# A change to a kernel

A Trainium2 kernel in Tile for eight cores. Each change is traced through the code before it is run; then its result is given, and at the end why.

## The inputs

From the reference program:

~~~python
D_MODEL = 1024
BATCH = 1
SEQ = 512
DEPTH = 1
CHUNK = 64
ATT_HEADS = 8
ATT_KV_HEADS = 2
HEAD_DIM = 64
WINDOW = 128
WIN_CHUNKS = WINDOW // CHUNK
ATT_WIDTH = ATT_HEADS * HEAD_DIM
KV_WIDTH = ATT_KV_HEADS * HEAD_DIM
SSD_INNER = D_MODEL
SSD_HEAD_DIM = 64
SSD_HEADS = SSD_INNER // SSD_HEAD_DIM
SSD_GROUPS = 2
SSD_STATE = 64
CONV_WIDTH = 4
SSD_CONV_DIM = SSD_INNER + 2 * SSD_GROUPS * SSD_STATE
DT_MIN = 0.001
DT_MAX = 0.1
N_EXPERT_GROUPS = 4
EXPERTS_PER_GROUP = 8
N_EXPERTS = N_EXPERT_GROUPS * EXPERTS_PER_GROUP
TOP_K_INNER = 2
D_FF_EXPERT = 256
PLE_DIM = 256
LN_EPS = 1e-5
RMS_EPS = 1e-5
DN_ALPHA = (2 * DEPTH) ** 0.25
DN_BETA = (8 * DEPTH) ** -0.25
NEG_INF = -1e30
IN_PROJ_DIM = ATT_WIDTH + 2 * KV_WIDTH + SSD_INNER + SSD_CONV_DIM + SSD_HEADS + 2 * D_MODEL
kernel_name = 'hybrid_swa_ssd_hmoe_deepnorm'
~~~

The reference program's inputs, by name, type and shape, before any split over the cores:

~~~text
x: bfloat16 [1, 512, 1024]
p: bfloat16 [1, 1, 512, 256]
ln0_w: bfloat16 [1024]
ln0_b: bfloat16 [1024]
w_in: bfloat16 [1, 1024, 5136]
b_gate: bfloat16 [1, 2, 1024]
conv_w: bfloat16 [1, 4, 1280]
conv_b: bfloat16 [1, 1280]
dt_bias: bfloat16 [1, 16]
a_log: bfloat16 [1, 16]
d_skip: bfloat16 [1, 16]
ssd_norm_w: bfloat16 [1, 1024]
sinks: bfloat16 [1, 8]
w_out_attn: bfloat16 [1, 512, 1024]
w_out_ssd: bfloat16 [1, 1024, 1024]
w_out: bfloat16 [1, 1024, 1024]
ln1_w: bfloat16 [1, 1024]
ln1_b: bfloat16 [1, 1024]
w_router_group: bfloat16 [1, 1024, 4]
b_router_group: bfloat16 [1, 4]
w_router_expert: bfloat16 [1, 1024, 32]
b_router_expert: bfloat16 [1, 32]
w_exp_gate: bfloat16 [1, 4, 8, 1024, 256]
w_exp_up: bfloat16 [1, 4, 8, 1024, 256]
w_exp_down: bfloat16 [1, 4, 8, 256, 1024]
w_ple: bfloat16 [1, 256, 1024]
w_ple_gate: bfloat16 [1, 1024, 1024]
b_ple_gate: bfloat16 [1, 1024]
ln2_w: bfloat16 [1, 1024]
ln2_b: bfloat16 [1, 1024]
~~~

## The kernel

This version passes the check below. Parts that the changes do not touch are left out, as marked.

~~~python
import numpy as np
import ml_dtypes
from concourse import mybir
import concourse.bass as bass
BF = mybir.dt.bfloat16
F32 = mybir.dt.float32
AF = mybir.ActivationFunctionType
OP = mybir.AluOpType
AX = mybir.AxisListType
C8 = ("core_a", "core_b", "hbm")
GROUPS = [list(range(8))]
ALPHA = 2.0 ** 0.25
NEG = -1e30
CAP = 64
CAP2 = 32
PIECES = {(0, 1): 2, (0, 3): 2, (1, 1): 2, (1, 2): 1, (1, 3): 1}
def input_shard_spec():
    exp = (None, ("core_a", "core_b"), "hbm", None, None)
    return {
        "p": (None, None, C8, None),
        "b_gate": (None, None, C8),
        "dt_bias": (None, C8),
# ... lines 23 to 31 left out
    ident = np.eye(128, dtype=np.float32)
# ... lines 33 to 52 left out
def kernel(tc, ins, outs):
    E = mybir.EngineType
    with tc.manual_schedule(engines={E.Activation, E.PE, E.DVE, E.SP}):
        _body(tc, ins, outs)
def _body(tc, ins, outs):
    nc = tc.nc
    pid = nc.partition_id()
    grp = nc.snap(pid // 4) if hasattr(nc, "snap") else pid // 4
    cb_np, cf_np, ab_np = _consts()
    cb_d = nc.inline_tensor(cb_np, name="c_bf")
    cf_d = nc.inline_tensor(cf_np, name="c_f32")
    ab_d = nc.inline_tensor(ab_np, name="c_ab")
    wpool_cm = tc.tile_pool(name="w", bufs=1)
    p1_cm = tc.tile_pool(name="ps1", bufs=1, space=bass.MemoryType.PSUM)
    pp_cm = tc.tile_pool(name="ps", bufs=7, space=bass.MemoryType.PSUM)
    with wpool_cm as W, pp_cm as PP, p1_cm as P1:
        def ps(name, shape=(128, 512), dt=F32):
            return PP.tile(list(shape), dt, tag="ps", name=name)
        def ps1(name, shape=(128, 512), dt=F32):
            return P1.tile(list(shape), dt, tag="ps1", name=name)
        share = {"rowv0": "pe", "rowv1": "pTs", "rowv2": "MM", "rowv3": "LL", "r2": "hT", "s3": "wp", "r3": "wa", "r4": "ws", "wed": "xx", "h2": "wg", "Pm": "MM", "PT": "LL", "xg": "sc",
                 "ysl": "rowm", "gs": "pe", "h1f": "pTs", "sg": "ho", "h1p": "dg", "sq": "qT", "yn": "kT",
                 "att": "xsT", "yw": "xdt", "s4": "sz", "pre": "thx", "s2": "thb", "h1b": "thz", "act": "Bt", "h1": "Gb", "ga": "rowm", "ex": "d1x",
                 "pu": "Ct", "h1c": "rsB", "gsc": "xp", "sgm": "zs"}
        def sb(name, shape, dt=BF):
            return W.tile(list(shape), dt, name=name, tag="t_" + share.get(name, name))
        xx = sb("xx", [128, 2, 4, 1024])
        x, xn = xx[:, 0], xx[:, 1]
        xv = ins["x"][0].rearrange("(b p) d -> p b d", p=128)
        cb = sb("cb", [128, cb_np.shape[1]])
# ... lines 83 to 86 left out
        srow = sb("srow", [1, 8])
        sd, ad, gd = nc.sync.dma_start, nc.scalar.dma_start, nc.gpsimd.dma_start
        rowv = lambda ap, k: ap.rearrange("(k p) -> k p", k=k)
        cw = ins["conv_w"][0]
        cbv = ins["conv_b"][0]
        ad(out=x[:, 0, :], in_=xv[:, 0, :])
        sd(out=cb[:, 0:128], in_=cb_d[:, 0:128])
        sd(out=x[:, 1, :], in_=xv[:, 1, :])
        ad(out=x[:, 2, :], in_=xv[:, 2, :])
        sd(out=va[0:8, :], in_=rowv(ins["ln0_w"][:], 8))
        sd(out=va[8:16, :], in_=rowv(ins["ln0_b"][:], 8))
        sd(out=x[:, 3, :], in_=xv[:, 3, :])
        nc.scalar.preload_act_table_set("natural_log_exp_and_others")
        sd(out=cb[:, 128:768], in_=cb_d[:, 128:768])
        sd(out=vr[0:4, :], in_=cw[:, bass.ds(pid * 128, 128)])
        sd(out=vr[4:8, :].rearrange("j (u c) -> j u c", u=2), in_=cw[:, 1024:1280].rearrange("j (u g c) -> j u g c", u=2, g=2)[:, :, bass.ds(grp, 1), :].squeeze(2))
        sd(out=srow[:, 0:2], in_=ins["dt_bias"][:, :])
        sd(out=srow[:, 2:4], in_=ins["a_log"][:, :])
        sd(out=srow[:, 4:6], in_=ins["d_skip"][:, :])
        sd(out=srow[:, 6:7], in_=ins["sinks"][:, :])
        rowvs = [sb("rowv%d" % j, [1, 1024]) for j in range(6)]
        rows = {}
        for j, nm in enumerate(("ln0_w", "ln0_b", "ln1_w", "ln1_b", "ln2_w", "ln2_b")):
            rows[nm] = sb("row_" + nm, [128, 512])
            if j < 4:
                sd(out=rowvs[j][:], in_=ins[nm][:].unsqueeze(0) if j < 2 else ins[nm][0:1, :])
        sd(out=vr[8:10, :], in_=ins["b_gate"][0])
        sd(out=vr[10:18, :], in_=rowv(ins["ssd_norm_w"][0], 8))
        sd(out=vr[18:26, :], in_=rowv(ins["ln1_w"][0], 8))
        sd(out=vr[26:34, :], in_=rowv(ins["ln1_b"][0], 8))
        sd(out=cbr[:, 0:128], in_=cbv[bass.ds(pid * 128, 128)].unsqueeze(0))
        sd(out=cbr[:, 128:256].rearrange("o (u c) -> o u c", u=2), in_=cbv[1024:1280].rearrange("(o u g c) -> o u g c", o=1, u=2, g=2)[:, :, bass.ds(grp, 1), :].squeeze(2))
        ident, uincl, ones_b = (cb[:, 128 * j:128 * (j + 1)] for j in range(3))
        ux = cb[:, 128:640]
        maskneg, ustr = cb[:, 640:768], cb[:, 768:896]
# ... lines 122 to 124 left out
        wi = ins["w_in"][0].rearrange("(k p) c -> p k c", p=128)
        wp = sb("wp", [128, 4, 8, 128])
        wx, wbc, wqk, wz = (wp[:, j] for j in range(4))
        wvd = sb("wvd", [128, 8, 66])
        wg = sb("wg", [128, 2, 8, 128])
        gd(out=wqk[:, :, 0:64], in_=wi[:, :, bass.ds(pid * 64, 64)])
        gd(out=wqk[:, :, 64:128], in_=wi[:, :, bass.ds(grp * 64 + 512, 64)])
        gd(out=wvd[:, :, 64:66], in_=wi[:, :, bass.ds(pid * 2 + 3072, 2)])
        gd(out=wvd[:, :, 0:64], in_=wi[:, :, bass.ds(grp * 64 + 640, 64)])
        gd(out=wx, in_=wi[:, :, bass.ds(pid * 128 + 1792, 128)])
        for u in range(2):
            gd(out=wbc[:, :, 64 * u:64 * u + 64], in_=wi[:, :, bass.ds(grp * 64 + 2816 + 128 * u, 64)])
        ab = sb("ab", [128, 258], F32)
        sd(out=ab[:], in_=ab_d[bass.ds(pid, 1)].squeeze(0))
        sd(out=cf[:], in_=cf_d[:, :])
        sd(out=cb[:, 768:], in_=cb_d[:, 768:])
        flight = []
        def big(out, in_, depth=3, after=None):
            i = nc.sync.dma_start(out=out, in_=in_)
            for j in ([flight[-depth]] if len(flight) >= depth else []) + ([after] if after is not None else []):
                tc.add_manual_dep(i.ins, j.ins.name, mybir.DependencyInfo(mybir.DependencyClass.Sync, mybir.DependencyReason.DATA), reason="bounded prefetch")
            flight.append(i)
# ... lines 147 to 149 left out
        wa = sb("wa", [128, 4, 1024])
        big(wa[:], ins["w_out_attn"][0].rearrange("(r p) c -> p r c", p=128))
        ws = sb("ws", [128, 8, 1024])
        wsv = ins["w_out_ssd"][0].rearrange("(r p) c -> p r c", p=128)
        for j in range(4):
            big(ws[:, 2 * j:2 * j + 2], wsv[:, 2 * j:2 * j + 2])
        wo = sb("wo", [128, 8, 1024])
        wov = ins["w_out"][0].rearrange("(r p) c -> p r c", p=128)
        for j in range(4):
            big(wo[:, 2 * j:2 * j + 2], wov[:, 2 * j:2 * j + 2])
        xo = sb("xo", [128, 512])
        for c in range(2):
            cs = slice(512 * c, 512 * c + 512)
            hs = slice(64 * c, 64 * c + 64)
            gd(out=xo[hs, :], in_=ins["x"][0][bass.ds(pid * 64, 64), cs])
        wrb = sb("wrb", [128, 8, 36])
        gd(out=wrb[:, :, 0:4], in_=ins["w_router_group"][0].rearrange("(k p) c -> p k c", p=128))
        gd(out=wrb[:, :, 4:36], in_=ins["w_router_expert"][0].rearrange("(k p) c -> p k c", p=128))
        rb = sb("rb", [1, 36])
        gd(out=rb[:, 0:4], in_=ins["b_router_group"][:, :])
        gd(out=rb[:, 4:36], in_=ins["b_router_expert"][:, :])
        for j, nm in ((4, "ln2_w"), (5, "ln2_b")):
            gd(out=rowvs[j][:], in_=ins[nm][0:1, :])
        brow = sb("brow", [1, 1024])
        gd(out=brow[:], in_=ins["b_ple_gate"][0:1, :])
        po = sb("po", [64, 256])
        gd(out=po[:], in_=ins["p"][0, 0])
        cn = sb("cn", [128, 8], F32)
        nc.vector.memset(cn[:, 0:1], 1e-5)
        nc.vector.memset(cn[:, 1:2], -0.5)
        one5 = sb("one5", [128, 512])
        nc.vector.memset(one5[:], 1.0)
        xp = sb("xp", [128, 2, 516])
        nc.vector.memset(xp[:, :, 0:3], 0.0)
        def warm(name, n, pool=ps1):
            pw_ = pool("warm" + name)
            for _ in range(n):
                nc.tensor.matmul(pw_[:], one5[:, 0:128], one5[:], start=True, stop=True)
        def spread(j, pool, n=0):
            pr_ = pool("prow_%d" % j)
            for _ in range(n):
                nc.tensor.matmul(pr_[:], one5[:, 0:128], one5[:], start=True, stop=True)
            for c in range(2):
                nc.tensor.matmul(pr_[64 * c:64 * c + 64, :], ones_b[0:1, 0:64], rowvs[j][:, 512 * c:512 * c + 512], start=True, stop=True, skip_group_check=True)
            return pr_
        def rstd_act(var_ap, out_ap, scale=1.0):
            nc.scalar.activation(out_ap, var_ap, AF.Ln, scale=scale, bias=cn[0:out_ap.shape[0], 0:1])
            nc.scalar.activation(out_ap, out_ap, AF.Exp, scale=-0.5)
        st0 = sb("st0", [128, 4, 2, 6], F32)
        mv0 = sb("mv0", [128, 4, 2], F32)
        rs0 = sb("rs0", [128, 4], F32)
        sa0 = sb("sa0", [128, 2], F32)
        hT = sb("hT", [128, 8, 512])
        vf = sb("vf", [128, 56], F32)
        def stats0(b):
            for c in range(2):
                nc.vector.bn_stats(st0[:, b, c, :], x[:, b, 512 * c:512 * c + 512])
            nc.vector.bn_aggr(mv0[:, b, :], st0[:, b].rearrange("p a c -> p (a c)"))
        warm("0", 8)
        pT = [ps("pT%d" % u, [128, 2, 512], BF) for u in range(4)]
        pva = ps1("pva", [128, 50], BF)
        def norm0(b):
            nc.vector.tensor_scalar(xn[:, b, :], x[:, b, :], mv0[:, b, 0:1], rs0[:, b:b + 1], OP.subtract, OP.mult)
        def trans0(b):
            for k in range(8):
                nc.tensor.transpose(pT[k // 2][:, k % 2, 128 * b:128 * b + 128], xn[:, b, 128 * k:128 * k + 128], ident)
        stats0(0)
        rstd_act(mv0[:, 0, 1:2], rs0[:, 0:1])
        nc.scalar.activation(xn[:, 2, :], x[:, 2, :], AF.Identity, accum_out=sa0[:, 0:1])
        stats0(1)
        norm0(0)
        rstd_act(mv0[:, 1, 1:2], rs0[:, 1:2])
        nc.scalar.activation(xn[:, 2, :], x[:, 2, :], AF.Square, accum_out=sa0[:, 1:2])
        nc.tensor.transpose(pva[:, 0:16], va[:], ident[0:16, 0:16])
        trans0(0)
        row_ps = {}
        for j, nm in enumerate(("ln0_w", "ln0_b")):
            row_ps[nm] = spread(j, ps)
        stats0(3)
        nc.vector.tensor_copy(vf[:, 0:16], pva[:, 0:16])
        rstd_act(mv0[:, 3, 1:2], rs0[:, 3:4])
        nc.vector.tensor_scalar(mv0[:, 2, :], sa0[:], 1.0 / 1024, None, OP.mult)
        nc.vector.scalar_tensor_tensor(sa0[:, 0:1], mv0[:, 2, 0:1], mv0[:, 2, 0:1], mv0[:, 2, 1:2], OP.mult, OP.subtract)
        nc.vector.tensor_scalar(mv0[:, 2, 1:2], sa0[:, 0:1], -1.0, 0.0, OP.mult, OP.max)
        rstd_act(mv0[:, 2, 1:2], rs0[:, 2:3])
        for nm in row_ps:
            nc.scalar.activation(rows[nm][:], row_ps[nm][:], AF.Copy)
        norm0(1)
        trans0(1)
        norm0(3)
        trans0(3)
        norm0(2)
        trans0(2)
        warm("1", 5, ps)
        for k in range(8):
            src = pT[k // 2][:, k % 2, :]
            if k in (0, 1, 6):
                nc.scalar.activation(hT[:, k, :], src, AF.Identity, scale=vf[:, k:k + 1], bias=vf[:, 8 + k:9 + k])
            else:
                nc.vector.tensor_scalar(hT[:, k, :], src, vf[:, k:k + 1], vf[:, 8 + k:9 + k], OP.mult, OP.add)
        nc.tensor.transpose(pva[:, 16:50], vr[:], ident[0:34, 0:34])
        nc.vector.tensor_copy(vf[:, 16:50], pva[:, 16:50])
        vfb = sb("vfb", [128, 16])
        nc.vector.tensor_copy(vfb[:], pva[:, 34:50])
        dg = sb("dg", [128, 2, 4, 128])
        for c in range(2):
            for j in range(4):
                nc.gpsimd.tensor_scalar(dg[:, c, j, :], ident, vf[:, 16 + 4 * c + j:17 + 4 * c + j], None, OP.mult)
        psr = ps1("psr", [128, 7])
        nc.tensor.matmul(psr[:], ones_b[0:1, :], srow[:, 0:7], start=True, stop=True)
        sv = sb("sv", [128, 8], F32)
        nc.vector.tensor_copy(sv[:, 0:2], psr[:, 0:2])
# ... lines 262 to 264 left out
        nc.vector.tensor_copy(sv[:, 6:7], psr[:, 6:7])
        def proj(name, w):
            pt = ps(name)
            for k in range(8):
                nc.tensor.matmul(pt[:], w[:, k, :], hT[:, k, :], start=(k == 0), stop=(k == 7))
            return pt
        pvd = ps("pvd", [128, 4, 66])
# ... lines 272 to 281 left out
        dAb = sb("dAb", [128, 2, 4, 2])
        nc.vector.tensor_tensor(d1[:], pvd[:, :, 64:66], sv[:, 0:2].unsqueeze(1).to_broadcast([128, 4, 2]), OP.add)
        nc.scalar.activation(d2[:], d1[:], AF.Abs)
        nc.scalar.activation(d3[:], d2[:], AF.Exp, scale=-1.0)
# ... lines 286 to 290 left out
        nc.vector.scalar_tensor_tensor(dtt[:], d1[:], 0.0, d2[:], OP.max, OP.add)
        nc.vector.scalar_tensor_tensor(dA[:], dtt[:], -1.0, sv[:, 2:4].unsqueeze(1).to_broadcast([128, 4, 2]), OP.mult, OP.mult)
        nc.vector.tensor_copy(dAb[:, 0], dA[:])
        nc.vector.tensor_tensor(dAb[:, 1], dA[:], dAb[:, 0], OP.subtract)
        qT = sb("qT", [64, 512])
        kT = sb("kT", [64, 512])
        nc.scalar.activation(qT[:], pqk[0:64, :], AF.Copy)
        nc.vector.tensor_copy(kT[:], pqk[64:128, :])
        px = proj("px", wx)
        nc.scalar.activation(xp[:, 0, 3:515], px[:], AF.Copy)
        for j, nm in ((2, "ln1_w"), (3, "ln1_b")):
            prb = spread(j, ps)
            nc.scalar.activation(rows[nm][:], prb[:], AF.Copy)
        pac = ps1("pac", [128, 4, 2])
        for i in range(2):
            nc.tensor.matmul(pac[:], uincl, dAb[:, i], start=(i == 0), stop=False, skip_group_check=True)
        for c in range(3):
            for i in range(2):
                nc.tensor.matmul(pac[:, c + 1:4, :], ones_b, dAb[:, i, c:c + 1, :].to_broadcast([128, 3 - c, 2]), start=False, stop=(c == 2 and i == 1), skip_group_check=True)
        nac = sb("nac", [128, 4, 2], F32)
        nc.vector.tensor_scalar(nac[:], pac[:], -1.0, None, OP.mult)
        prow = [ps("prow0"), ps("prow1")]
        rowm = sb("rowm", [128, 2, 4, 128], F32)
        LL = sb("LL", [128, 2, 1280])
        offs = [0, 512, 896, 1152]
        def prow_mm(h):
            for c in range(4):
                for i in range(2):
                    nc.tensor.matmul(prow[h][:, 128 * c:512], dAb[:, i, c, h:h + 1].to_broadcast([128, 128]), ux[:, 0:512 - 128 * c], start=(c == 0 and i == 0), stop=(c == 3 and i == 1), skip_group_check=True)
        def rowmask(h):
            nc.vector.tensor_tensor(rowm[:, h], prow[h][:].rearrange("p (b l) -> p b l", b=4), maskneg.unsqueeze(1).to_broadcast([128, 4, 128]), OP.add)
        def decay(h):
            for q in range(4):
                if q < 3:
                    nc.scalar.activation(LL[:, h, offs[q] + 128:offs[q] + 512 - 128 * q], prow[h][:, 128 * (q + 1):512], AF.Exp, bias=nac[:, q, h:h + 1])
                nc.scalar.activation(LL[:, h, offs[q]:offs[q] + 128], rowm[:, h, q, :], AF.Exp, bias=nac[:, q, h:h + 1])
        pair_n = []
        def pair_begin(src):
            st = sb("stp%d" % len(pair_n), [128, 12], F32)
            pair_n.append(1)
            nc.vector.bn_stats(st[:, 0:6], src)
            return st
        def pair_end(st, mv, pool=ps1):
            psw = pool("psw%d" % len(pair_n), [128, 6])
            pair_n.append(1)
            nc.tensor.matmul(psw[:], swapf, st[:, 0:6], start=True, stop=True)
            nc.vector.tensor_copy(st[:, 6:12], psw[:])
            nc.vector.bn_aggr(mv, st[:])
        def pair_stats(src, mv):
            pair_end(pair_begin(src), mv)
        mvo = sb("mvo", [128, 2], F32)
        rso = sb("rso", [128, 1], F32)
        ho = sb("ho", [128, 512], F32)
# ... lines 344 to 346 left out
        sc = sb("sc", [128, 4, 256], F32)
# ... lines 348 to 362 left out
        es = sb("es", [128, 4], F32)
# ... lines 364 to 371 left out
        def conv(name, c):
            pt = ps(name)
            for j in range(4):
                nc.tensor.matmul(pt[:], dg[:, c, j, :], xp[:, c, j:j + 512], start=(j == 0), stop=False)
            nc.tensor.matmul(pt[:], cbr[:, 128 * c:128 * c + 128], one5[0:1, :], start=False, stop=True)
            return pt
# ... lines 378 to 386 left out
        def pexp(i):
            nc.scalar.activation(pe[:, i, :], sc[:, i, :], AF.Exp, bias=nmx[:, i:i + 1], accum_out=sm[:, i:i + 1])
# ... lines 389 to 394 left out
        nc.vector.scalar_tensor_tensor(xsT[:], thx[:], 1.0, pcx[:], OP.add, OP.mult)
        st_o = pair_begin(xo[:])
        pxs = ps("pxs", [128, 4, 128], BF)
        for b in range(4):
            nc.tensor.transpose(pxs[:, b, :], xsT[:, 128 * b:128 * b + 128], ident)
        def half(pt, w, ks):
            for k in ks:
                nc.tensor.matmul(pt[:], w[:, k, :], hT[:, k, :], start=(k == 0), stop=(k == 7))
        pgt0 = ps("pgt0")
        half(pgt0, wg[:, 0], range(4))
        nc.vector.scalar_tensor_tensor(Bt[:], thb[0:64, :], 1.0, pcb[0:64, :], OP.add, OP.mult)
        nc.vector.scalar_tensor_tensor(Ct[:], thb[64:128, :], 1.0, pcb[64:128, :], OP.add, OP.mult)
        pg = [ps("pg0"), ps("pg1"), ps("pg2", [128, 256])]
        gap = [pg[0][:], pg[1][:, 0:384], pg[2][:], pg[1][:, 384:512]]
        for q in range(4):
            nc.tensor.matmul(gap[q], Bt[:, 128 * q:128 * q + 128], Ct[:, 128 * q:512], start=True, stop=True)
        half(pgt0, wg[:, 0], range(4, 8))
        pz = proj("pz", wz)
        xdt = sb("xdt", [128, 4, 2, 64])
        nc.vector.tensor_tensor(xdt[:], pxs[:].rearrange("p b (h e) -> p b h e", h=2), dts[:].unsqueeze(3).to_broadcast([128, 4, 2, 64]), OP.mult)
        nc.vector.tensor_tensor(sm[:], sm[:], es[:], OP.add)
        nc.vector.reciprocal(es[:], sm[:])
        for i in range(4):
            nc.gpsimd.tensor_scalar(pe[:, i, :], pe[:, i, :], es[:, i:i + 1], None, OP.mult)
        MM = sb("MM", [128, 2, 1280])
        Gb = sb("Gb", [128, 1280])
        for q in range(4):
            n = 512 - 128 * q
            nc.scalar.activation(Gb[:, offs[q]:offs[q] + n], gap[q], AF.Copy)
            nc.vector.tensor_tensor(MM[:, :, offs[q]:offs[q] + n], Gb[:, offs[q]:offs[q] + n].unsqueeze(1).to_broadcast([128, 2, n]), LL[:, :, offs[q]:offs[q] + n], OP.mult)
        sz = sb("sz", [128, 512])
        thz = sb("thz", [128, 512])
        s1g = [sb("s1g%d" % j, [128, 8, 64]) for j in range(2)]
        s1t = sb("s1t", [128, 8, 64])
        s1y = sb("s1y", [128, 8, 64])
        r1g = [sb("r1g%d" % j, [128, 8, 64]) for j in range(2)]
        r1t = sb("r1t", [128, 8, 64])
        r1y = sb("r1y", [128, 8, 64])
        st8 = lambda ap: ap.rearrange("p (s t) -> p s t", s=8)
        nc.scalar.activation(s1g[0][:], st8(pgt0[:]), AF.Tanh, scale=0.5, bias=hbg[:, 0:1])
        nc.scalar.activation(thz[:], pz[:], AF.Tanh, scale=0.5)
        nc.vector.scalar_tensor_tensor(sz[:], thz[:], 1.0, pz[:], OP.add, OP.mult)
        py = ps("py")
        nc.tensor.matmul(py[:], ddg[:], xsT[:], start=True, stop=False, skip_group_check=True)
        for q in range(4):
            n = 512 - 128 * q
            for h in range(2):
                nc.tensor.matmul(py[64 * h:64 * h + 64, 128 * q:512], xdt[:, q, h, :], MM[:, h, offs[q]:offs[q] + n], start=False, stop=(q == 3), skip_group_check=True)
        nc.scalar.preload_act_table_set("natural_log_exp_and_others")
        s1y_ready = nc.vector.tensor_tensor(s1y[:], st8(py[:]), st8(sz[:]), OP.mult)
        pair_end(st_o, mvo[:])
        pT2 = ps("pT2", [128, 8, 128], BF)
        for i in range(4):
            if i > 0:
                nc.tensor.transpose(pT2[:, 2 * i, :], pe[:, i, 0:128], ident)
            nc.tensor.transpose(pT2[:, 2 * i + 1, :], pe[:, i, 128:256], ident)
        pgt1 = ps("pgt1")
        half(pgt1, wg[:, 1], range(4))
        pTs = sb("pTs", [128, 8, 128])
        nc.scalar.activation(pTs[:, 1:8, :], pT2[:, 1:8, :], AF.Copy)
        pat = ps("pat")
        for i in range(4):
            if i > 0:
                nc.tensor.matmul(pat[:, 128 * i:128 * i + 128], v[:, i - 1].rearrange("p u d -> p (u d)"), pTs[:, 2 * i, :], start=True, stop=False)
            nc.tensor.matmul(pat[:, 128 * i:128 * i + 128], v[:, i].rearrange("p u d -> p (u d)"), pTs[:, 2 * i + 1, :], start=(i == 0), stop=True)
        half(pgt1, wg[:, 1], range(4, 8))
        nc.vector.tensor_copy(s1t[:], st8(pat[:]))
        nc.gpsimd.tensor_scalar(rso[:], mvo[:, 1:2], 1e-5, None, OP.add)
        nc.gpsimd.tensor_tensor(rso[:], rso[:], cn[:, 1:2], OP.pow)
        nc.vector.scalar_tensor_tensor(ho[:], xo[:], mvo[:, 0:1], rows["ln0_w"][:], OP.subtract, OP.mult)
        with tc.collective(replica_groups=GROUPS, shared_outs=[r1g[0][:], r1g[1][:], r1t[:], r1y[:]], sems=4) as cc:
            A2A = dict(rearrange="R p S f -> S p R f")
            tiles = ((r1y, s1y), (r1g[0], s1g[0]), (r1t, s1t), (r1g[1], s1g[1]))
            e1 = [cc.remote_dma_broadcast_einops(tiles[n][0][:], tiles[n][1][:], remote_sem=cc.sems[n], **A2A) for n in range(3)]
            for n in range(3):
                cc.wait_inc(cc.sems[n], e1[n], acquire=[tiles[n][0][:]])
            sq = sb("sq", [128, 8, 64])
            nc.scalar.activation(sq[:], r1y[:], AF.Square)
            yw = sb("yw", [128, 8, 64])
            nc.vector.tensor_tensor(yw[:], r1y[:], vf[:, 26:34].unsqueeze(2).to_broadcast([128, 8, 64]), OP.mult)
            prs = ps("prs", [128, 2, 64])
            for g in range(2):
                for r in range(4):
                    nc.tensor.matmul(prs[:, g, :], ones_b, sq[:, 4 * g + r, :], start=(r == 0), stop=(r == 3))
            rsn = sb("rsn", [128, 2, 64], F32)
            rstd_act(prs[:], rsn[:], scale=1.0 / 512)
            nc.scalar.preload_act_table_set("exp_and_others")
            s1g_ready = nc.scalar.activation(s1g[1][:], st8(pgt1[:]), AF.Tanh, scale=0.5, bias=hbg[:, 1:2])
            nc.scalar.preload_act_table_set("natural_log_exp_and_others")
            e1.append(cc.remote_dma_broadcast_einops(tiles[3][0][:], tiles[3][1][:], remote_sem=cc.sems[3], **A2A))
            cc.wait_inc(cc.sems[3], e1[3], acquire=[tiles[3][0][:]])
        att = sb("att", [128, 4, 64])
        rpair = r1t[:].rearrange("p (r u) f -> p r u f", u=2)
        nc.vector.tensor_tensor(att[:], rpair[:, :, 0], rpair[:, :, 1], OP.add)
        yn = sb("yn", [128, 2, 4, 64])
        nc.vector.tensor_tensor(yn[:], yw[:].rearrange("p (g r) t -> p g r t", g=2), rsn[:].unsqueeze(2).to_broadcast([128, 2, 4, 64]), OP.mult)
        nc.vector.scalar_tensor_tensor(ho[:], ho[:], rso[:], rows["ln0_b"][:], OP.mult, OP.add)
        nc.gpsimd.tensor_scalar(ho[:], ho[:], ALPHA, None, OP.mult)
        wrl = sb("wrl", [128, 8, 36], F32)
        nc.vector.tensor_tensor(wrl[:], wrb[:], vf[:, 34:42].unsqueeze(2).to_broadcast([128, 8, 36]), OP.mult)
        pya = ps("pya", [128, 8, 64])
        for j in range(8):
            for r in range(4):
                nc.tensor.matmul(pya[:, j, :], wa[:, r, 128 * j:128 * j + 128], att[:, r, :], start=(r == 0), stop=(r == 3))
        wpl = sb("wpl", [128, 2, 1024])
        big(wpl[:], ins["w_ple"][0].rearrange("(k p) c -> p k c", p=128), 2)
        wpg = sb("wpg", [128, 8, 1024])
        wpv = ins["w_ple_gate"][0].rearrange("(k p) c -> p k c", p=128)
        weg = sb("weg", [128, 4, 8, 256])
        weu = sb("weu", [128, 4, 8, 256])
        wed = sb("wed", [128, 4, 2, 1024])
        def load_gate(e):
            big(weg[:, e], ins["w_exp_gate"][0, 0, e].rearrange("(k p) f -> p k f", p=128), 2)
        def load_gate3(after):
            big(weg[:, 3], ins["w_exp_gate"][0, 0, 3].rearrange("(k p) f -> p k f", p=128), 2, after)
        def load_up(e, after=None):
            big(weu[:, e], ins["w_exp_up"][0, 0, e].rearrange("(k p) f -> p k f", p=128), 2, after)
        def load_ple(j):
            big(wpg[:, 2 * j:2 * j + 2], wpv[:, 2 * j:2 * j + 2], 2)
        load_gate(0)
        load_up(0, s1y_ready)
        load_gate(1)
        load_up(1, s1g_ready)
        load_ple(0)
        load_ple(1)
        load_gate(2)
        load_up(2)
        pys = [ps("pys%d" % u, [128, 4, 64]) for u in range(2)]
        for j in range(8):
            for r in range(8):
                nc.tensor.matmul(pys[j // 4][:, j % 4, :], ws[:, r, 128 * j:128 * j + 128], yn[:, r // 4, r % 4, :], start=(r == 0), stop=(r == 7))
        ga = sb("ga", [128, 512], F32)
        gs = sb("gs", [128, 512], F32)
# ... lines 528 to 534 left out
        h1p = sb("h1p", [128, 512], F32)
        h1c = sb("h1c", [128, 512], F32)
        h1 = sb("h1", [128, 512], F32)
        mv1 = sb("mv1", [128, 2], F32)
        nmu = sb("nmu", [128, 1], F32)
        rs1 = sb("rs1", [128, 1], F32)
        pm = ps("pm")
        for r in range(8):
            for c in range(2):
                nc.tensor.matmul(pm[64 * c:64 * c + 64, :], pre[:, r, :], wo[:, r, 512 * c:512 * c + 512], start=(r == 0), stop=(r == 7), skip_group_check=True)
        pob = sb("pob", [128, 2, 64])
        ppo = ps("ppo", [128, 2, 64], BF)
        for k in range(2):
            nc.tensor.transpose(ppo[:, k, :], po[:, 128 * k:128 * k + 128], ident[0:64, 0:64])
        pws = ps("pws", [64, 2, 36])
        for j in range(2):
            for k in range(8):
                nc.tensor.matmul(pws[:, j, :], vfb[:, 8 * j + k:8 * j + k + 1].to_broadcast([128, 64]), wrb[:, k, :], start=(k == 0), stop=(j == 0 and k == 7))
        nc.tensor.matmul(pws[:, 1, :], ones_b[0:1, 0:64], rb[:], start=False, stop=True)
        wsum = sb("wsum", [64, 2, 36], F32)
        nc.vector.scalar_tensor_tensor(h1p[:], pm[:], 0.5, ho[:], OP.mult, OP.add)
        ph = ps("ph", [128, 4, 128])
        for k in range(4):
            nc.tensor.transpose(ph[:, k, :], h1p[:, 128 * k:128 * k + 128], identf)
        h1f = sb("h1f", [128, 4, 128], F32)
        nc.scalar.activation(h1f[:], ph[:], AF.Copy)
        st_h = pair_begin(h1p[:])
        nc.vector.tensor_copy(pob[:], ppo[:])
# ... lines 563 to 567 left out
        for k in range(8):
            nc.tensor.matmul(plg[:], h1f[:, k % 4, 64 * (k // 4):64 * (k // 4) + 64], wrl[:, k, :], start=(k == 0), stop=(k == 7))
        nc.vector.scalar_tensor_tensor(h1c[:], h1p[:], mv1[:, 0:1], rows["ln1_w"][:], OP.subtract, OP.mult)
        s2 = sb("s2", [128, 512])
        r2 = sb("r2", [128, 4, 1024])
        r2m = sb("r2m", [128, 4, 32])
        r2w = sb("r2w", [128, 4, 32])
        s2m = sb("s2m", [64, 32])
        s2w = sb("s2w", [64, 32])
        with tc.collective(replica_groups=GROUPS, shared_outs=[r2[:], r2m[:], r2w[:]], sems=4) as cc:
            AGP = dict(repeat="R (a b) f -> S (R a) b f", sizes={"b": 4})
            def send_h(c):
                return cc.remote_dma_broadcast_einops(r2[:, :, 512 * c:512 * c + 512], s2[64 * c:64 * c + 64, :], remote_sem=cc.sems[c], **AGP)
            lg = sb("lg", [64, 36], F32)
            nc.vector.scalar_tensor_tensor(lg[:], wsum[:, 0, :], nmu[0:64, :], plg[:], OP.mult, OP.add)
# ... lines 583 to 587 left out
            el = sb("el", [64, 4, 8], F32)
            nc.vector.tensor_tensor(el[:], lg[:, 4:36].rearrange("p (g e) -> p g e", g=4), gm[:].unsqueeze(2).to_broadcast([64, 4, 8]), OP.add)
            elf = el[:].rearrange("p g e -> p (g e)")
            m8 = sb("m8", [64, 8], F32)
            nc.vector.max(m8[:], elf)
            nc.vector.tensor_scalar(s2m[:], elf, m8[:, 1:2], None, OP.is_ge)
            im = cc.remote_dma_broadcast_einops(r2m[:], s2m[:], remote_sem=cc.sems[2], **AGP)
            s2_ready = nc.vector.scalar_tensor_tensor(s2[:], h1c[:], rs1[:], rows["ln1_b"][:], OP.mult, OP.add)
            i0 = send_h(0)
            i1 = send_h(1)
            cc.wait_inc(cc.sems[2], im, acquire=[r2m[:]])
            load_gate3(s2_ready)
            load_up(3)
            for e in range(4):
                big(wed[:, e], ins["w_exp_down"][0, 0, e].rearrange("(k p) d -> p k d", p=128), 2, s2_ready)
            for j in (2, 3):
                load_ple(j)
            nc.gpsimd.tensor_scalar(h1[:], h1c[:], rs1[:], None, OP.mult)
            nc.gpsimd.tensor_tensor(h1[:], h1[:], rows["ln1_b"][:], OP.add)
            for nm, j in (("ln2_w", 4), ("ln2_b", 5)):
                row_ps[nm] = spread(j, ps)
            ppl = ps("ppl")
            for k in range(2):
                for c in range(2):
                    nc.tensor.matmul(ppl[64 * c:64 * c + 64, :], pob[:, k, :], wpl[:, k, 512 * c:512 * c + 512], start=(k == 0), stop=(k == 1), skip_group_check=True)
            warm("2", 5)
            h1b = sb("h1b", [128, 4, 128])
            phb = ps("phb", [128, 4, 128], BF)
            for k in range(4):
                nc.tensor.transpose(phb[:, k, :], s2[:, 128 * k:128 * k + 128], ident)
            nc.scalar.activation(h1b[:], phb[:], AF.Copy)
            nc.vector.tensor_scalar(t1[:, 1:2], t1[:, 0:1], -1.0, None, OP.mult)
            nc.vector.tensor_scalar(t1[:, 3:4], m8[:, 0:1], -1.0, None, OP.mult)
# ... lines 621 to 628 left out
            h2 = sb("h2", [128, 512], F32)
            sg = sb("sg", [128, 512], F32)
            pgl = ps1("pgl")
            def ple(k):
                for c in range(2):
                    nc.tensor.matmul(pgl[64 * c:64 * c + 64, :], h1b[:, k % 4, 64 * (k // 4):64 * (k // 4) + 64], wpg[:, k, 512 * c:512 * c + 512], start=False, stop=(k == 7), skip_group_check=True)
# ... lines 635 to 653 left out
            Pm = sb("Pm", [128, 4, 4, CAP])
            def slots(cap):
                Pv = Pm[:].rearrange("p b e c -> p (b e c)")[:, 0:16 * cap].rearrange("p (b e c) -> p b e c", b=4, e=4)
                for b in range(4):
                    nc.vector.tensor_tensor(Pv[:, b], iota[:, 0:cap].unsqueeze(1).to_broadcast([128, 4, cap]), posb[:, b, :].unsqueeze(2).to_broadcast([128, 4, cap]), OP.is_equal)
# ... lines 659 to 663 left out
            iw = cc.remote_dma_broadcast_einops(r2w[:], s2w[:], remote_sem=cc.sems[3], **AGP)
            cc.wait_inc(cc.sems[0], i0, acquire=[r2[:, :, 0:512]])
            cc.wait_inc(cc.sems[1], i1, acquire=[r2[:, :, 512:1024]])
            cc.wait_inc(cc.sems[3], iw, acquire=[r2w[:]])
        cmax = sb("cmax", [128, 1], F32)
# ... lines 669 to 673 left out
        xg = sb("xg", [128, 8, 4 * CAP])
        act = sb("act", [128, 4, 2, CAP])
        PT = sb("PT", [128, 2, 4, 128])
        wsl = sb("wsl", [128, 2], F32)
        ysl = sb("ysl", [128, 2, 1024])
        s3 = sb("s3", [128, 2, 4, 512])
        r3 = sb("r3", [128, 2, 4, 512])
# ... lines 681 to 758 left out
        RS = dict(rearrange="R (S a) b f -> S (R a) b f", sizes={"a": 16})
        def collect():
            pf = ps("pf")
            nc.tensor.matmul(pf[:], identf, h2[:], start=True, stop=False, skip_group_check=True)
            for c in range(2):
                for b in range(4):
                    nc.tensor.matmul(pf[64 * c:64 * c + 64, :], sel[:, b, :], r3[:, c, b, :], start=False, stop=(b == 3), skip_group_check=True)
            return pf
        with tc.collective(replica_groups=GROUPS, shared_outs=[r3[:]], sems=5) as cc:
            incs = []
            def send(c, b):
                bs = slice(b + 1 - PIECES[c, b], b + 1)
                incs.append((c, bs, cc.remote_dma_broadcast_einops(r3[:, c, bs], s3[:, c, bs], remote_sem=cc.sems[len(incs)], **RS)))
            moe_pass(True, CAP, send)
            for n, (c, bs, inc) in enumerate(incs):
                cc.wait_inc(cc.sems[n], inc, acquire=[r3[:, c, bs]])
        cnt = cnts[0]
        with tc.If(cnt > CAP):
# ... lines 777 to 786 left out
            with tc.collective(replica_groups=GROUPS, shared_outs=[r3[:]], sems=1) as cc:
                inc = cc.remote_dma_broadcast_einops(r3[:].rearrange("p c b f -> p (c b) f"), s3[:].rearrange("p c b f -> p (c b) f"), remote_sem=cc.sems[0], **RS)
                cc.wait_inc(cc.sems[0], inc, acquire=[r3[:]])
        pf = collect()
        mv2 = sb("mv2", [128, 2], F32)
# ... lines 792 to 795 left out
        nc.vector.scalar_tensor_tensor(h2[:], pf[:], mv2[:, 0:1], rows["ln2_w"][:], OP.subtract, OP.mult)
        nc.vector.scalar_tensor_tensor(s4[:], h2[:], rs2[:], rows["ln2_b"][:], OP.mult, OP.add)
        r4 = sb("r4", [128, 4, 1024])
        with tc.collective(replica_groups=GROUPS, shared_outs=[r4[:]], sems=2) as cc:
            incs = [cc.remote_dma_broadcast_einops(r4[:, :, 512 * c:512 * c + 512], s4[64 * c:64 * c + 64, :], remote_sem=cc.sems[c], repeat="R (a b) f -> S (R a) b f", sizes={"b": 4}) for c in range(2)]
            for c in range(2):
                cc.wait_inc(cc.sems[c], incs[c], acquire=[r4[:, :, 512 * c:512 * c + 512]])
        ov = outs[0][0].rearrange("(p b) f -> p b f", b=4)
        for c in range(2):
            nc.sync.dma_start(out=ov[:, :, 512 * c:512 * c + 512], in_=r4[:, :, 512 * c:512 * c + 512])
~~~

## The check

Each version is built for the chip and then run in the instruction-level simulator with its race detector on. The run must end, and the outputs must be finite and agree with the reference within bounds. A version can fail by a data race, a semaphore race, a deadlock, NaN or inf, wrong values, a read of memory that it has not written, or a refusal by the build. The simulator fills memory that was never written with NaN and refuses most reads of bytes that still belong to an earlier tile. Tile gives a tile its slot at its first write; tiles of one tag take their slots in the order in which the code first writes them, while other ready work may be reordered; a deadlock over slots is found when the kernel is built.

## Change 1, to the kernel above

~~~diff
--- before.py
+++ after.py
@@ -205,7 +205,7 @@
             for c in range(2):
                 nc.vector.bn_stats(st0[:, b, c, :], x[:, b, 512 * c:512 * c + 512])
             nc.vector.bn_aggr(mv0[:, b, :], st0[:, b].rearrange("p a c -> p (a c)"))
-        warm("0", 8)
+        warm("0", 13)
         pT = [ps("pT%d" % u, [128, 2, 512], BF) for u in range(4)]
         pva = ps1("pva", [128, 50], BF)
         def norm0(b):
@@ -222,9 +222,7 @@
         nc.scalar.activation(xn[:, 2, :], x[:, 2, :], AF.Square, accum_out=sa0[:, 1:2])
         nc.tensor.transpose(pva[:, 0:16], va[:], ident[0:16, 0:16])
         trans0(0)
-        row_ps = {}
-        for j, nm in enumerate(("ln0_w", "ln0_b")):
-            row_ps[nm] = spread(j, ps)
+        warm("a", 7, ps)
         stats0(3)
         nc.vector.tensor_copy(vf[:, 0:16], pva[:, 0:16])
         rstd_act(mv0[:, 3, 1:2], rs0[:, 3:4])
@@ -232,15 +230,13 @@
         nc.vector.scalar_tensor_tensor(sa0[:, 0:1], mv0[:, 2, 0:1], mv0[:, 2, 0:1], mv0[:, 2, 1:2], OP.mult, OP.subtract)
         nc.vector.tensor_scalar(mv0[:, 2, 1:2], sa0[:, 0:1], -1.0, 0.0, OP.mult, OP.max)
         rstd_act(mv0[:, 2, 1:2], rs0[:, 2:3])
-        for nm in row_ps:
-            nc.scalar.activation(rows[nm][:], row_ps[nm][:], AF.Copy)
         norm0(1)
         trans0(1)
         norm0(3)
         trans0(3)
         norm0(2)
         trans0(2)
-        warm("1", 5, ps)
+        warm("1", 9, ps)
         for k in range(8):
             src = pT[k // 2][:, k % 2, :]
             if k in (0, 1, 6):
@@ -298,9 +294,6 @@
         nc.vector.tensor_copy(kT[:], pqk[64:128, :])
         px = proj("px", wx)
         nc.scalar.activation(xp[:, 0, 3:515], px[:], AF.Copy)
-        for j, nm in ((2, "ln1_w"), (3, "ln1_b")):
-            prb = spread(j, ps)
-            nc.scalar.activation(rows[nm][:], prb[:], AF.Copy)
         pac = ps1("pac", [128, 4, 2])
         for i in range(2):
             nc.tensor.matmul(pac[:], uincl, dAb[:, i], start=(i == 0), stop=False, skip_group_check=True)
@@ -409,19 +402,26 @@
         for q in range(4):
             nc.tensor.matmul(gap[q], Bt[:, 128 * q:128 * q + 128], Ct[:, 128 * q:512], start=True, stop=True)
         half(pgt0, wg[:, 0], range(4, 8))
-        pz = proj("pz", wz)
+        pz = ps("pz")
+        half(pz, wz, range(5))
+        pT2 = ps("pT2", [128, 8, 128], BF)
+        for i in range(4):
+            if i > 0:
+                nc.tensor.transpose(pT2[:, 2 * i, :], pe[:, i, 0:128], ident)
+            nc.tensor.transpose(pT2[:, 2 * i + 1, :], pe[:, i, 128:256], ident)
+        half(pz, wz, range(5, 8))
         xdt = sb("xdt", [128, 4, 2, 64])
         nc.vector.tensor_tensor(xdt[:], pxs[:].rearrange("p b (h e) -> p b h e", h=2), dts[:].unsqueeze(3).to_broadcast([128, 4, 2, 64]), OP.mult)
         nc.vector.tensor_tensor(sm[:], sm[:], es[:], OP.add)
         nc.vector.reciprocal(es[:], sm[:])
-        for i in range(4):
-            nc.gpsimd.tensor_scalar(pe[:, i, :], pe[:, i, :], es[:, i:i + 1], None, OP.mult)
         MM = sb("MM", [128, 2, 1280])
         Gb = sb("Gb", [128, 1280])
         for q in range(4):
             n = 512 - 128 * q
             nc.scalar.activation(Gb[:, offs[q]:offs[q] + n], gap[q], AF.Copy)
             nc.vector.tensor_tensor(MM[:, :, offs[q]:offs[q] + n], Gb[:, offs[q]:offs[q] + n].unsqueeze(1).to_broadcast([128, 2, n]), LL[:, :, offs[q]:offs[q] + n], OP.mult)
+        for i in range(4):
+            nc.vector.tensor_scalar(pe[:, i, :], pe[:, i, :], es[:, i:i + 1], None, OP.mult)
         sz = sb("sz", [128, 512])
         thz = sb("thz", [128, 512])
         s1g = [sb("s1g%d" % j, [128, 8, 64]) for j in range(2)]
@@ -433,6 +433,8 @@
         st8 = lambda ap: ap.rearrange("p (s t) -> p s t", s=8)
         nc.scalar.activation(s1g[0][:], st8(pgt0[:]), AF.Tanh, scale=0.5, bias=hbg[:, 0:1])
         nc.scalar.activation(thz[:], pz[:], AF.Tanh, scale=0.5)
+        pTs = sb("pTs", [128, 8, 128])
+        nc.scalar.activation(pTs[:, 1:8, :], pT2[:, 1:8, :], AF.Copy)
         nc.vector.scalar_tensor_tensor(sz[:], thz[:], 1.0, pz[:], OP.add, OP.mult)
         py = ps("py")
         nc.tensor.matmul(py[:], ddg[:], xsT[:], start=True, stop=False, skip_group_check=True)
@@ -443,25 +445,20 @@
         nc.scalar.preload_act_table_set("natural_log_exp_and_others")
         s1y_ready = nc.vector.tensor_tensor(s1y[:], st8(py[:]), st8(sz[:]), OP.mult)
         pair_end(st_o, mvo[:])
-        pT2 = ps("pT2", [128, 8, 128], BF)
-        for i in range(4):
-            if i > 0:
-                nc.tensor.transpose(pT2[:, 2 * i, :], pe[:, i, 0:128], ident)
-            nc.tensor.transpose(pT2[:, 2 * i + 1, :], pe[:, i, 128:256], ident)
+        def row(j, nm):
+            pr = spread(j, ps)
+            nc.scalar.activation(rows[nm][:], pr[:], AF.Copy)
         pgt1 = ps("pgt1")
-        half(pgt1, wg[:, 1], range(4))
-        pTs = sb("pTs", [128, 8, 128])
-        nc.scalar.activation(pTs[:, 1:8, :], pT2[:, 1:8, :], AF.Copy)
+        half(pgt1, wg[:, 1], range(2))
         pat = ps("pat")
         for i in range(4):
             if i > 0:
                 nc.tensor.matmul(pat[:, 128 * i:128 * i + 128], v[:, i - 1].rearrange("p u d -> p (u d)"), pTs[:, 2 * i, :], start=True, stop=False)
             nc.tensor.matmul(pat[:, 128 * i:128 * i + 128], v[:, i].rearrange("p u d -> p (u d)"), pTs[:, 2 * i + 1, :], start=(i == 0), stop=True)
-        half(pgt1, wg[:, 1], range(4, 8))
-        nc.vector.tensor_copy(s1t[:], st8(pat[:]))
+        half(pgt1, wg[:, 1], range(2, 8))
+        s1t_ready = nc.vector.tensor_copy(s1t[:], st8(pat[:]))
         nc.gpsimd.tensor_scalar(rso[:], mvo[:, 1:2], 1e-5, None, OP.add)
         nc.gpsimd.tensor_tensor(rso[:], rso[:], cn[:, 1:2], OP.pow)
-        nc.vector.scalar_tensor_tensor(ho[:], xo[:], mvo[:, 0:1], rows["ln0_w"][:], OP.subtract, OP.mult)
         with tc.collective(replica_groups=GROUPS, shared_outs=[r1g[0][:], r1g[1][:], r1t[:], r1y[:]], sems=4) as cc:
             A2A = dict(rearrange="R p S f -> S p R f")
             tiles = ((r1y, s1y), (r1g[0], s1g[0]), (r1t, s1t), (r1g[1], s1g[1]))
@@ -476,11 +473,15 @@
             for g in range(2):
                 for r in range(4):
                     nc.tensor.matmul(prs[:, g, :], ones_b, sq[:, 4 * g + r, :], start=(r == 0), stop=(r == 3))
+            row_ps = {}
+            row01 = [spread(j, ps) for j in range(2)]
             rsn = sb("rsn", [128, 2, 64], F32)
             rstd_act(prs[:], rsn[:], scale=1.0 / 512)
             nc.scalar.preload_act_table_set("exp_and_others")
             s1g_ready = nc.scalar.activation(s1g[1][:], st8(pgt1[:]), AF.Tanh, scale=0.5, bias=hbg[:, 1:2])
             nc.scalar.preload_act_table_set("natural_log_exp_and_others")
+            for j, nm in enumerate(("ln0_w", "ln0_b")):
+                nc.scalar.activation(rows[nm][:], row01[j][:], AF.Copy)
             e1.append(cc.remote_dma_broadcast_einops(tiles[3][0][:], tiles[3][1][:], remote_sem=cc.sems[3], **A2A))
             cc.wait_inc(cc.sems[3], e1[3], acquire=[tiles[3][0][:]])
         att = sb("att", [128, 4, 64])
@@ -488,8 +489,6 @@
         nc.vector.tensor_tensor(att[:], rpair[:, :, 0], rpair[:, :, 1], OP.add)
         yn = sb("yn", [128, 2, 4, 64])
         nc.vector.tensor_tensor(yn[:], yw[:].rearrange("p (g r) t -> p g r t", g=2), rsn[:].unsqueeze(2).to_broadcast([128, 2, 4, 64]), OP.mult)
-        nc.vector.scalar_tensor_tensor(ho[:], ho[:], rso[:], rows["ln0_b"][:], OP.mult, OP.add)
-        nc.gpsimd.tensor_scalar(ho[:], ho[:], ALPHA, None, OP.mult)
         wrl = sb("wrl", [128, 8, 36], F32)
         nc.vector.tensor_tensor(wrl[:], wrb[:], vf[:, 34:42].unsqueeze(2).to_broadcast([128, 8, 36]), OP.mult)
         pya = ps("pya", [128, 8, 64])
@@ -503,18 +502,16 @@
         weg = sb("weg", [128, 4, 8, 256])
         weu = sb("weu", [128, 4, 8, 256])
         wed = sb("wed", [128, 4, 2, 1024])
-        def load_gate(e):
-            big(weg[:, e], ins["w_exp_gate"][0, 0, e].rearrange("(k p) f -> p k f", p=128), 2)
-        def load_gate3(after):
-            big(weg[:, 3], ins["w_exp_gate"][0, 0, 3].rearrange("(k p) f -> p k f", p=128), 2, after)
+        def load_gate(e, after=None):
+            big(weg[:, e], ins["w_exp_gate"][0, 0, e].rearrange("(k p) f -> p k f", p=128), 2, after)
         def load_up(e, after=None):
             big(weu[:, e], ins["w_exp_up"][0, 0, e].rearrange("(k p) f -> p k f", p=128), 2, after)
         def load_ple(j):
             big(wpg[:, 2 * j:2 * j + 2], wpv[:, 2 * j:2 * j + 2], 2)
         load_gate(0)
-        load_up(0, s1y_ready)
-        load_gate(1)
-        load_up(1, s1g_ready)
+        load_up(0, s1t_ready)
+        load_gate(1, s1g_ready)
+        load_up(1)
         load_ple(0)
         load_ple(1)
         load_gate(2)
@@ -538,6 +535,8 @@
         mv1 = sb("mv1", [128, 2], F32)
         nmu = sb("nmu", [128, 1], F32)
         rs1 = sb("rs1", [128, 1], F32)
+        row(2, "ln1_w")
+        row(3, "ln1_b")
         pm = ps("pm")
         for r in range(8):
             for c in range(2):
@@ -552,6 +551,9 @@
                 nc.tensor.matmul(pws[:, j, :], vfb[:, 8 * j + k:8 * j + k + 1].to_broadcast([128, 64]), wrb[:, k, :], start=(k == 0), stop=(j == 0 and k == 7))
         nc.tensor.matmul(pws[:, 1, :], ones_b[0:1, 0:64], rb[:], start=False, stop=True)
         wsum = sb("wsum", [64, 2, 36], F32)
+        nc.vector.scalar_tensor_tensor(ho[:], xo[:], mvo[:, 0:1], rows["ln0_w"][:], OP.subtract, OP.mult)
+        nc.vector.scalar_tensor_tensor(ho[:], ho[:], rso[:], rows["ln0_b"][:], OP.mult, OP.add)
+        nc.vector.tensor_scalar(ho[:], ho[:], ALPHA, None, OP.mult)
         nc.vector.scalar_tensor_tensor(h1p[:], pm[:], 0.5, ho[:], OP.mult, OP.add)
         ph = ps("ph", [128, 4, 128])
         for k in range(4):
@@ -596,7 +598,7 @@
             i0 = send_h(0)
             i1 = send_h(1)
             cc.wait_inc(cc.sems[2], im, acquire=[r2m[:]])
-            load_gate3(s2_ready)
+            load_gate(3, s2_ready)
             load_up(3)
             for e in range(4):
                 big(wed[:, e], ins["w_exp_down"][0, 0, e].rearrange("(k p) d -> p k d", p=128), 2, s2_ready)
~~~

### Trace

1. The diff, hunk by hunk.
 - `warm("0", 13)`: five more matmuls into the single `ps1` bank.
 - `warm("a", 7, ps)` replaces `spread(0)` and `spread(1)`: one `ps` tile. The early reads of `rowvs[0]` and `rowvs[1]` go.
 - The two early ACT copies into `rows["ln0_w"]` and `rows["ln0_b"]` go; `warm("1", 9, ps)` grows by four matmuls.
 - After `px`, `spread(2)` and `spread(3)` with their ACT copies go.
 - `pz` is split 5 + 3 around `pT2` and its seven transposes of `pe`.
 - The `pe` scaling by `es` moves from GpSimd to VectorE, after the `MM` loop.
 - `pTs` and its copy move up, after `thz`.
 - `row(j, nm)` is defined; `half(pgt1, ...)` is split 2 + 6; `s1t_ready` is named; the first `ho` line goes.
 - In the first collective, `row01` spreads 0 and 1 after `prs`, copied by ACT after the second Tanh.
 - Two `ho` lines go after `yn`; `load_gate` gains `after`; the prefetch waits change.
 - `row(2, "ln1_w")` and `row(3, "ln1_b")` are added before `pm`.
 - Three `ho` lines are added before `h1p`, the last now on VectorE.
 - `load_gate3` becomes `load_gate(3, s2_ready)`.

2. Warm matmuls. All read `one5`, written by `nc.vector.memset(one5[:], 1.0)` before any of them. Output [128, 512] F32 is 2 KiB, one bank. `warm0` sits in `ps1` and `pva` follows it there; nothing reads `warm0`, so its release waits only for its own matmuls. In tag `ps`, `pT0`..`pT3` hold four of seven slots; `warma` and `warm1` take two more. This closes with room left.

3. PSUM slots around the moved `pT2`. First writes run `pxs`, `pgt0`, `pg0`, `pg1`, `pg2`, `pz`, `pT2`: seven tiles in seven banks. The convolution tiles must be gone by then; their last printed readers are the `xsT`, `Bt` and `Ct` lines, which do not wait on `pT2`. Next, `py` can take the bank of `pxs`, freed by the `xdt` multiply, which stands before it. `pgt1` can follow `pgt0`, read by the first Tanh. `pat`, `prs` and the two `row01` tiles follow `pg0`, `pg1`, `pg2` and `pz`, whose readers (`Gb` copies, `thz`, `sz`) all come earlier. No cycle comes from PSUM.

4. `pT2` operands. `pT2` is [128, 8, 128] BF, 2 KiB, one bank. The transposes read `pe[:, i, 0:128]` and `pe[:, i, 128:256]`, in the code written by `pexp`. Is that `pe` the normalized one? Before the change, the order was `pe` multiplied by `es[:, i:i + 1]`, then the transposes. Now the transposes come first and `nc.vector.tensor_scalar(pe[:, i, :], pe[:, i, :], es[:, i:i + 1], None, OP.mult)` follows. Dependencies are tracked in code order, so the scaling becomes a write after read: it waits for the transposes and its result reaches nobody. For i = 0, 1 and 3 alike, `pTs` carries unscaled exponentials.

5. Does a later line divide by the sum? `pat` multiplies `pTs` by `v`; `s1t` is a plain copy of `pat`; `att` adds two halves of `r1t`. `es` is per query, which is the partition of `pe` and the column of `pTs`, and no printed later line applies it. The attention output is too large by the row sum `sm + es`. That would be wrong values, if the run gets there.

6. The moved reads of `rowvs`. They are made by `sb("rowv%d" % j, [1, 1024])`, and `sb` takes its tag through `share`. The dict holds `"rowv0": "pe", "rowv1": "pTs", "rowv2": "MM", "rowv3": "LL"`, and no hunk touches it. Pool `w` has `bufs=1`, so each pair has one slot. Who holds the slot, and until when?
 - `rowv3` is first written by `sd(out=rowvs[j][:], ...)` near the start, so it owns the `t_LL` slot.
 - Its release needs all its accessors. Before the change the last was `spread(3)` right after `px`, ahead of `decay`.
 - After the change the only reader is `row(3, "ln1_b")`, after the `pys` matmuls.
 - `LL` is first written in `decay` by `nc.scalar.activation(LL[:, h, ...], ...)`, so that write waits for the late `spread(3)`.

7. Can `spread(3)` run before `LL` is written? It is a TensorE matmul, and PE is in `manual_schedule(engines={E.Activation, E.PE, E.DVE, E.SP})`. On PE it stands behind the `py` matmuls, which read `MM[:, h, offs[q]:offs[q] + n]`. `MM` is the product of `Gb` and `LL`. The cycle is: `LL` write waits for the release of `rowv3`; that waits for `spread(3)`; that stands behind `py`; `py` waits for `MM`; `MM` waits for `LL`. Could a reordering escape it? The output of `spread(3)` is a tile of tag `ps`, and first writes within a tag keep code order, so it also follows the first write of later tiles such as `pys0`, whose matmul reads `yn`, which comes from `r1y`, sent from `s1y`, which reads `py`. The loop stays closed.

8. The other three tags.
 - `t_MM`: `rowv2` is read only in `row(2, ...)`; `MM` is written before `py`, so the same loop forms.
 - `t_pe`: `rowv0` is now read in `row01`, behind the transposes of `pe` on PE and after `pT2` in tag `ps`. `pe` cannot be written until `row01[0]` has run: a loop.
 - `t_pTs`: `rowv1` is read in `row01[1]`, behind the `pat` matmuls that read `pTs`: a loop.
 Overwriting `rowv` instead of waiting is not possible here, since a slot changes owner only after its release.

9. VectorE in place of GpSimd. The `pe` scaling and `ho` by `ALPHA` have SBUF operands starting at partition 0, with one tensor input each; the Trainium skill page on VectorE allows a [P, 1] pointer scalar and an immediate. Legal.

10. The `ho` chain. `rows["ln0_w"]` and `rows["ln0_b"]` are written by ACT in the collective, before the moved reads. `mvo` comes from `pair_end` and `rso` from GpSimd, both earlier in code. The data order closes; `ho` has its own slot until `sg`, first written later.

11. Prefetches. `load_up(0, s1t_ready)` waits for a VectorE copy and `load_gate(1, s1g_ready)` for an ACT Tanh; both precede the loads in code and neither reads `weg` or `weu`. Semaphore counts in the collectives are unchanged. `row_ps = {}` is set before `row_ps[nm]` for `ln2`. No fault here.

12. Weighing. Two faults stand. The slot cycles on `t_LL`, `t_MM`, `t_pe` and `t_pTs` hold on every schedule and are met when slots are assigned, while the kernel is built. The missing normalization is also certain, but would only show in a finished run. The forecast is a deadlock over slots, from late `rowv0`..`rowv3` reads whose single slots are needed earlier by `pe`, `pTs`, `MM` and `LL`.

Verdict before the run: it deadlocks (chance of passing: 2 in 100).

### Result

The version deadlocked.

~~~text
concourse.bass_interp.DeadlockException: Deadlock detected!
Tile LL_444 (needed by I-457, InstActivation from kernel.py::318) is waiting for a slot of tag 't_LL' of pool 'w' (bufs=1); all of that tag's slots are held by rowv3_153.
If the tiles on a line above must be live at the same time, raise bufs= for their tag or give some of them another tag.
Core 0, ins I-458, InstActivation from kernel.py::319 deadlocked waiting for instruction I-457, InstActivation from kernel.py::318 to start in instruction I-458
Core 0, ins I-459, InstActivation from kernel.py::318 deadlocked waiting for instruction I-457, InstActivation from kernel.py::318 to start in instruction I-459
Core 0, ins I-459, InstActivation from kernel.py::318 deadlocked waiting for instruction I-458, InstActivation from kernel.py::319 to start in instruction I-459
Core 0, ins I-460, InstActivation from kernel.py::319 deadlocked waiting for instruction I-459, InstActivation from kernel.py::318 to start in instruction I-460
Core 0, ins I-461, InstActivation from kernel.py::318 deadlocked waiting for instruction I-460, InstActivation from kernel.py::319 to start in instruction I-461
Core 0, ins I-461, InstActivation from kernel.py::318 deadlocked waiting for instruction I-459, InstActivation from kernel.py::318 to start in instruction I-461
Core 0, ins I-463, InstActivation from kernel.py::319 deadlocked waiting for instruction I-462, InstActivation from kernel.py::319 to start in instruction I-463
Core 0, ins I-517, InstActivation from kernel.py::318 deadlocked waiting for instruction I-463, InstA
~~~

## Trying a fix

Step 7: `LL_444`, needed by I-457, waits in `t_LL` (bufs=1) for `rowv3_153`; the message is cut. Step 8 adds the other three rows, step 4 the late `pe` scaling. Repair: slots whose next writers do not feed those reads, without SBUF growth, and scaling before the transposes.

~~~diff
--- before.py
+++ after.py
@@ -71,5 +71,5 @@
         def ps1(name, shape=(128, 512), dt=F32):
             return P1.tile(list(shape), dt, tag="ps1", name=name)
-        share = {"rowv0": "pe", "rowv1": "pTs", "rowv2": "MM", "rowv3": "LL", "r2": "hT", "s3": "wp", "r3": "wa", "r4": "ws", "wed": "xx", "h2": "wg", "Pm": "MM", "PT": "LL", "xg": "sc",
+        share = {"rowv0": "weg", "rowv1": "weu", "rowv2": "ho", "rowv3": "wpg", "r2": "hT", "s3": "wp", "r3": "wa", "r4": "ws", "wed": "xx", "h2": "wg", "Pm": "MM", "PT": "LL", "xg": "sc",
                  "ysl": "rowm", "gs": "pe", "h1f": "pTs", "sg": "ho", "h1p": "dg", "sq": "qT", "yn": "kT",
                  "att": "xsT", "yw": "xdt", "s4": "sz", "pre": "thx", "s2": "thb", "h1b": "thz", "act": "Bt", "h1": "Gb", "ga": "rowm", "ex": "d1x",
@@ -405,4 +405,8 @@
         pz = ps("pz")
         half(pz, wz, range(5))
+        nc.vector.tensor_tensor(sm[:], sm[:], es[:], OP.add)
+        nc.vector.reciprocal(es[:], sm[:])
+        for i in range(4):
+            nc.vector.tensor_scalar(pe[:, i, :], pe[:, i, :], es[:, i:i + 1], None, OP.mult)
         pT2 = ps("pT2", [128, 8, 128], BF)
         for i in range(4):
@@ -413,6 +417,4 @@
         xdt = sb("xdt", [128, 4, 2, 64])
         nc.vector.tensor_tensor(xdt[:], pxs[:].rearrange("p b (h e) -> p b h e", h=2), dts[:].unsqueeze(3).to_broadcast([128, 4, 2, 64]), OP.mult)
-        nc.vector.tensor_tensor(sm[:], sm[:], es[:], OP.add)
-        nc.vector.reciprocal(es[:], sm[:])
         MM = sb("MM", [128, 2, 1280])
         Gb = sb("Gb", [128, 1280])
@@ -421,6 +423,4 @@
             nc.scalar.activation(Gb[:, offs[q]:offs[q] + n], gap[q], AF.Copy)
             nc.vector.tensor_tensor(MM[:, :, offs[q]:offs[q] + n], Gb[:, offs[q]:offs[q] + n].unsqueeze(1).to_broadcast([128, 2, n]), LL[:, :, offs[q]:offs[q] + n], OP.mult)
-        for i in range(4):
-            nc.vector.tensor_scalar(pe[:, i, :], pe[:, i, :], es[:, i:i + 1], None, OP.mult)
         sz = sb("sz", [128, 512])
         thz = sb("thz", [128, 512])
~~~

`weg`, `weu` and `wpg` are loaded by SP, and no row read waits for those loads; `ho` is now first written after `row(2)` in code. Each host slot holds at least the 2048 bytes of a row, so SBUF does not grow. The scaling waits only for the exponentials and sums. The main risk is the `wpg` load, which stands in code before its slot is released by `row(3)`, and PSUM use in left-out lines. A pass is likely. Chance of passing: 77 in 100.

The patched version passed the check.

The pass confirms the cause for `t_LL`; the other three circles and the scaling order were not tested alone, nor was the patch run on a chip. It cures the fault for the check. The change's place for the scaling, after the `MM` loop, is given up, and loads of `weg`, `weu` and `wpg` now wait for row reads. "waits only for the exponentials and sums": it also follows `Bt` and `Ct` on VectorE. That nothing writes `ho` before `row(2)` rests partly on left-out lines.

## Why change 1 failed

The deciding rule is that a single slot passes on only when all accesses of the old tile are done. Before the change `spread(2)` and `spread(3)` stood right after `px`, ahead of `decay`, and `spread(0)` and `spread(1)` stood before `pe` and `pTs` were written. For the scaling the rule is code order: a reader gets the value of the last write before it, and the GpSimd loop over `pe` stood before the transposes.

On a chip. The build stops while the instructions are being ordered, so no program exists and nothing reaches a chip.

The trace in hindsight. The forecast was right, and by the real cause. Step 6 decided it by asking who holds the slot and until when, and step 7 closed the circle, with a second route through `pys0` that does not lean on the PE queue. The message settles `t_LL` alone; the circles of step 8 on `t_pe`, `t_pTs` and `t_MM` were not run by themselves. Steps 3 to 5 rest partly on left-out lines about the convolution tiles and `pe`. The second fault, of steps 4 and 5, never showed in a run: the deadlock came first, and the patched version already scales `pe` before its transposes. Its pass shows that this order agrees with the reference, not what the other order would have given.

To carry over. When a change moves the last access of a tile to a later place, look up which tiles share its tag and how many slots the tag has. Then check that the first write of the tile that must take over its slot is not needed, through any chain, before the moved access can run.
